# A change to a kernel

A Trainium2 kernel in raw Bass. Each change is traced through the code before it is run; then its result is given, and at the end why.

## The inputs

From the reference program:

~~~python
D_MODEL = 1024
BATCH = 1
SEQ = 256
DEPTH = 2
HEAD_DIM = 64
N_MIXERS = 4
GROUP_HEADS = D_MODEL // HEAD_DIM // N_MIXERS
GROUP_WIDTH = GROUP_HEADS * HEAD_DIM
MIX_WIDTH = N_MIXERS * GROUP_WIDTH
MLA_Q_RANK = 256
MLA_KV_RANK = 128
MLA_NOPE = 64
MLA_ROPE = 32
MLA_V = HEAD_DIM
DIL_CONFIGS = ((128, 1), (512, 4), (2048, 16))
DIFF_QK = HEAD_DIM // 2
DIFF_V = HEAD_DIM
D_FF_DENSE = 2816
N_EXPERTS = 8
TOP_K = 2
D_FF_EXPERT = 3584
N_DENSE = (DEPTH + 1) // 2
N_MOE = DEPTH // 2
ROPE_THETA = 10000.0
NORM_EPS = 1e-6
BLOCK = 128
NEG_INF = -1e30
IN_SIZES = (MLA_Q_RANK, MLA_KV_RANK, MLA_ROPE,
            GROUP_WIDTH, GROUP_WIDTH, GROUP_WIDTH,
            GROUP_WIDTH, GROUP_WIDTH, GROUP_WIDTH, GROUP_HEADS,
            GROUP_WIDTH, GROUP_WIDTH, GROUP_WIDTH)
IN_WIDTH = 2724
kernel_name = 'hybrid_parallel_group_decoder'
_drawn_inputs = setup_inputs
def setup_inputs(seed: int = 0) -> dict:
    key = jax.random.key(seed)
    ks = jax.random.split(key, 24)
    gain = lambda k, shape: 1.0 + _normal(k, shape, 0.01)
    return {
        'x': _normal(ks[0], (BATCH, SEQ, D_MODEL), 1.0),
        'g_mix': gain(ks[1], (DEPTH, D_MODEL)),
        'w_in': _normal(ks[2], (DEPTH, D_MODEL, IN_WIDTH), D_MODEL ** -0.5),
        'b_forget': _normal(ks[3], (DEPTH, GROUP_HEADS), 0.1),
        'g_q_lat': gain(ks[4], (DEPTH, MLA_Q_RANK)),
        'g_kv_lat': gain(ks[5], (DEPTH, MLA_KV_RANK)),
        'w_uq': _normal(ks[6], (DEPTH, MLA_Q_RANK, GROUP_HEADS * (MLA_NOPE + MLA_ROPE)), MLA_Q_RANK ** -0.5),
        'w_ukv': _normal(ks[7], (DEPTH, MLA_KV_RANK, GROUP_HEADS * (MLA_NOPE + MLA_V)), MLA_KV_RANK ** -0.5),
        'lambda_q1': _normal(ks[8], (DEPTH, DIFF_QK), 0.1),
        'lambda_k1': _normal(ks[9], (DEPTH, DIFF_QK), 0.1),
        'lambda_q2': _normal(ks[10], (DEPTH, DIFF_QK), 0.1),
        'lambda_k2': _normal(ks[11], (DEPTH, DIFF_QK), 0.1),
        'g_diff_sub': gain(ks[12], (DEPTH, DIFF_V)),
        'w_out': _normal(ks[13], (DEPTH, MIX_WIDTH, D_MODEL), MIX_WIDTH ** -0.5),
        'g_ffn': gain(ks[14], (DEPTH, D_MODEL)),
        'w_ffn_gate': _normal(ks[15], (N_DENSE, D_MODEL, D_FF_DENSE), D_MODEL ** -0.5),
        'w_ffn_up': _normal(ks[16], (N_DENSE, D_MODEL, D_FF_DENSE), D_MODEL ** -0.5),
        'w_ffn_down': _normal(ks[17], (N_DENSE, D_FF_DENSE, D_MODEL), D_FF_DENSE ** -0.5),
        'w_router': _normal(ks[18], (N_MOE, D_MODEL, N_EXPERTS), D_MODEL ** -0.5),
        'w_exp_gate': _normal(ks[19], (N_MOE, N_EXPERTS, D_MODEL, D_FF_EXPERT), D_MODEL ** -0.5),
        'w_exp_up': _normal(ks[20], (N_MOE, N_EXPERTS, D_MODEL, D_FF_EXPERT), D_MODEL ** -0.5),
        'w_exp_down': _normal(ks[21], (N_MOE, N_EXPERTS, D_FF_EXPERT, D_MODEL), D_FF_EXPERT ** -0.5),
        'g_final': gain(ks[22], (D_MODEL,)),
    }
def setup_inputs(seed=0):
    import zlib
    import numpy as np
    out = dict(_drawn_inputs(seed))
    spreads = {}
    factors = {'g_mix': 3.965,
     'g_q_lat': 8.0,
     'g_kv_lat': 8.0,
     'g_diff_sub': 16.034,
     'g_final': 31.929,
     'g_ffn': 5.279}
    for name, (base, spread) in spreads.items():
        noise = np.random.default_rng([zlib.crc32(name.encode()), seed]).standard_normal(out[name].shape)
        drawn = base * np.exp(spread * noise) if base else spread * noise
        out[name] = jnp.asarray(drawn.astype(out[name].dtype))
    for name, factor in factors.items():
        out[name] = (out[name] * factor).astype(out[name].dtype)
    return out
~~~

## The kernel

This version passes the check below. Parts that the changes do not touch are left out, as marked.

~~~python
import math
from contextlib import ExitStack
import concourse.bass as bass
import numpy as np
from concourse import mybir
F32 = mybir.dt.float32
F32R = mybir.dt.float32r
I32 = mybir.dt.int32
U32 = mybir.dt.uint32
ALU = mybir.AluOpType
ACT = mybir.ActivationFunctionType
AX = mybir.AxisListType
P = 128
D_MODEL, SEQ, DEPTH = 1024, 256, 2
TILES = SEQ // P
KC = D_MODEL // P
HEADS, HEAD_DIM = 4, 64
# ... lines 18 to 22 left out
D_FF, D_FF_EXPERT, EXPERTS = 2816, 3584, 8
# ... lines 24 to 32 left out
NZ = len(Z_COLS)
RING = 7
SLOT = 4096
FW = 512
FF_STEPS = -(-D_FF // FW)
EX_STEPS = D_FF_EXPERT // FW
EX_CHUNKS = 3 * EX_STEPS
# ... lines 40 to 100 left out
def _constants():
    p = np.arange(P)[:, None]
    d1 = P + p - np.arange(SEQ)[None, :]
    count = sum(((d1 >= 0) & (d1 % dil == 0) & (d1 <= win)).astype(int) for win, dil in DIL_CONFIGS)
    parts = [
# ... lines 106 to 114 left out
        ("empty", np.stack([0 * p, SEQ + p, 0 * p], axis=2).repeat(EXPERTS, axis=1).reshape(P, 3 * EXPERTS)),
    ]
    for half in (16, 32):
        inv = np.float32(10000.0) ** (-np.arange(half, dtype=np.float32) / np.float32(half))
        for t in range(TILES):
            ang = (np.arange(P, dtype=np.float32)[:, None] + P * t) * inv[None, :].astype(np.float32)
            parts += [(f"cos{half}_{t}", np.cos(ang)), (f"sin{half}_{t}", np.sin(ang)),
                      (f"nsin{half}_{t}", -np.sin(ang))]
    at = 0
    for name, a in parts:
        CONST[name] = (at, a.shape[1])
        at += a.shape[1]
    return np.ascontiguousarray(np.concatenate([a for _, a in parts], axis=1).astype(np.float32))
CONSTANTS = _constants()
ALL = slice(None)
def plan_chunks(w):
# ... lines 131 to 133 left out
    for l in range(DEPTH):
        for c in range(NZ):
# ... lines 136 to 139 left out
            if c == 2:
                chunks.append([(0, (KC, b - a + HEADS), slice(0, b - a), rows(w["w_in"][l][:, a:b])),
                               (0, (KC, b - a + HEADS), slice(b - a, None),
                                rows(w["w_in"][l][:, FCOL:FCOL + HEADS]))])
            else:
                chunks.append([(0, (KC, b - a), ALL, rows(w["w_in"][l][:, a:b]))])
        for h in range(2):
            chunks.append([(0, (KC, FW), ALL, rows(w["w_out"][l][:, h * FW:(h + 1) * FW]))])
        if l == 0:
            for kind, s in ff_order(FF_STEPS):
                a, b = s * FW, min((s + 1) * FW, D_FF)
                if kind == "d":
                    chunks.append([(0, ((b - a) // P, D_MODEL), ALL, rows(w["w_ffn_down"][0][a:b, :]))])
                else:
                    src = w["w_ffn_gate"] if kind == "g" else w["w_ffn_up"]
                    chunks.append([(0, (KC, b - a), ALL, rows(src[0][:, a:b]))])
    return chunks
def tasks(steps):
    order = ff_order(steps)
    out = {}
    for j in range(steps):
        at = order.index(("u", j))
        for what, n in (("silu", at), ("act", at + 1), ("parts", at + 2)):
            out.setdefault(min(n, len(order) - 1), []).append((what, j))
    return out
def ff_order(steps):
    out = []
    for s in range(steps):
        out += [("g", s), ("u", s)]
        if s:
            out.append(("d", s - 1))
    return out + [("d", steps - 1)]
UNITS = 4
EX_UNITS = 4 * EX_CHUNKS
assert EX_UNITS % UNITS == 0
# ... lines 175 to 179 left out
FF_AT = L_CHUNKS
L1_AT = L_CHUNKS + 3 * FF_STEPS
# ... lines 182 to 185 left out
EX_POS = {c: i for i, c in enumerate(ff_order(EX_STEPS))}
FF_POS = {c: FF_AT + i for i, c in enumerate(ff_order(FF_STEPS))}
HT_BASE = {0: 0, 2: 4, 3: 8}
def tile_half(n, b):
    return divmod(b, 2) if n % 2 else (b % 2, b // 2)
MIXER_CHUNKS = ["Z0", "Z1", "LM", "Z2", "Z3", "Z4", "Z5", "W0", "W1"]
def mixer_chunk(l, name):
# ... lines 193 to 201 stand in the diff
M1_SLOTS = (1, 2, 3, 0)
def slot_plan():
    ff = [FF_SLOTS[k % RING] for k in range(2 * RING)] + [4, 5, 6, 4]
    assert len(ff) == L1_AT - FF_AT
    return [m % RING_A for m in range(L_CHUNKS)] + ff + [M1_SLOTS[m % RING_A] for m in range(L_CHUNKS)]
SLOT_OF = slot_plan()
def chunk_slot(n):
    return SLOT_OF[n] if n < EX_AT else EX_SLOTS[(n - EX_AT) % RING]
def units_through(n):
    if FF_AT <= n < L1_AT:
        kind, s = ff_order(FF_STEPS)[n - FF_AT]
        return FF_UNIT[(kind, s)] + ff_quarters(s)
# ... lines 214 to 217 left out
def build(nc, w, out):
# ... lines 219 to 232 left out
    with ExitStack() as ctx:
        def sb(name, shape, dt=F32):
            return ctx.enter_context(nc.sbuf_tensor(name, shape, dt))
        def sem(name):
            return ctx.enter_context(nc.semaphore(name))
        ps = ctx.enter_context(nc.psum_tensor("ps", [P, 8, 512], F32))
# ... lines 239 to 242 left out
        split = sb("split", [P, UNITS, 2, 1024], F32R)
        hTs = sb("hTs", [P, 2, KC, SEQ], F32R)
        x = sb("x", [P, TILES, D_MODEL])
        hn = sb("hn", [P, TILES, D_MODEL])
        y = hn
        hT = sb("hT", [P, KC, SEQ])
        yTs = hTs
# ... lines 250 to 258 left out
        w_r = sb("w_r", [P, KC, EXPERTS])
# ... lines 260 to 288 left out
        wideT = mx("wideT", [P, 2, HEADS, SEQ])
        pairT = mx("pairT", [P, 2, 2, SEQ])
        E = mx("E", [P, 2, 1024])
        pT = mx("pT", [P, 2, 8, P])
        qA = z[:, :, 0:HEADS * QK_A]
        latn = E[:, :, :].rearrange("p a b -> p (a b)")[:, 0:TILES * 384].rearrange("p (t n) -> p t n", t=TILES)
        latT = pT[:, :, :, :].rearrange("p a b c -> p (a b c)")[:, 0:3 * SEQ].rearrange("p (c n) -> p c n", c=3)
        mixer_mem.close()
# ... lines 297 to 302 stand in the diff
        slots = sb("slots", [P, 2, TILES, EXPERTS])
        slot_f = sb("slot_f", [P, 2, TILES])
        slot_i = sb("slot_i", [P, 2, TILES], U32)
        facts = sb("facts", [P, 2, TILES, 3], U32)
        sel = sb("sel", [P, TILES, SLOTS])
        back_id = sb("back_id", [P, 1 + TILES])
        xgTs = [hTs[:, :, :, :].rearrange("p i c n -> p (i c n)")[:, b * 2 * KC * SLOTS:(b + 1) * 2 * KC * SLOTS].rearrange(
            "p (i c n) -> p i c n", i=2, c=KC) for b in range(2)]
        ex_actTs = [acts[:, :, b * FW:(b + 1) * FW].rearrange("p i (q n) -> p i q n", q=4) for b in range(2)]
        ex_act = [ff_act[:, b * FW:(b + 1) * FW] for b in range(2)]
        xg = hn[:, 0, :]
        ex_out = hn[:, 1, :]
        hn_d = nc.dram_tensor("hn_rows", (SEQ, D_MODEL), F32).ap()
        xy_d = nc.dram_tensor("xy_rows", (SEQ + P, D_MODEL), F32).ap()
# ... lines 317 to 370 left out
        hi_done = sem("hi_done")
        lo_done = sem("lo_done")
        unit_done = sem("unit_done")
        hTh_done = sem("hTh_done")
        hTl_done = sem("hTl_done")
        ff_sd = sem("ff_silu")
        ff_ad = sem("ff_act")
# ... lines 378 to 383 stand in the diff
        empty_done, empty_out = sem("empty_done"), sem("empty_out")
        hn_out, xy_out, xy_again = sem("hn_out"), sem("xy_out"), sem("xy_again")
        sel_done = sem("sel_done")
        slots_done = sem("slots_done")
        slots_out = sem("slots_out")
        meta_in = sem("meta_in")
        xg_in = sem("xg_in")
# ... lines 391 to 406 left out
        def gains(n):
            a = GAIN_AT["g_ffn" if n % 2 else "g_mix"] + (n // 2) * KC
            return g_cols[:, a:a + KC]
# ... lines 410 to 414 left out
        def mixer_part(l, j):
# ... lines 416 to 422 left out
            return n, ks, wid, slot_view(n, 0, (KC, wid))[:, ks[0]:ks[0] + 2, :]
# ... lines 424 to 430 left out
        def ex_unit(u, cols=1024):
            return split[:, u % UNITS, 0, 0:cols], split[:, u % UNITS, 1, 0:cols]
        def as_block(ap, n):
            return ap.rearrange("p (a b) -> p a b", a=n)
        def ff_parts(kind, s):
            n, nq = FF_POS[(kind, s)], ff_quarters(s)
            if kind == "d":
                w_c = slot_view(n, 0, (nq, D_MODEL))
                return [(FF_UNIT[(kind, s)] + q, w_c[:, q:q + 1, :]) for q in range(nq)]
            w_c = slot_view(n, 0, (KC, nq * P))
            return [(FF_UNIT[(kind, s)] + q, w_c[:, :, q * P:(q + 1) * P]) for q in range(nq)]
# ... lines 442 to 453 left out
        def _(sp):
# ... lines 455 to 475 left out
            for name in ("g_mix", "g_ffn"):
                a = GAIN_AT[name]
                first.append((g_rows[a:a + DEPTH * KC, :], w[name].rearrange("l (c p) -> (l c) p", p=P)))
# ... lines 479 to 485 left out
            for dst, src in first:
                sp.dma_start(dst, src).then_inc(first_in, 16)
# ... lines 488 to 499 left out
            for dst, src in small:
                sp.dma_start(dst, src).then_inc(small_in, 16)
# ... lines 502 to 507 left out
            def expert_chunk(i, e, c):
# ... lines 509 to 512 left out
                kind, s = ff_order(EX_STEPS)[c % EX_CHUNKS]
                if kind == "d":
                    dst = slot_view(n, 0, (4, D_MODEL))
                    src = down_w[:, bass.ds(e * FQ + 4 * s, 4), :]
                else:
                    dst = slot_view(n, 0, (KC, FW))
                    src = (gate_w if kind == "g" else up_w)[:, bass.ds(e * KC, KC), s * FW:(s + 1) * FW]
                sp.dma_start(dst, src).then_inc(slot_in[chunk_slot(n)], 16)
# ... lines 521 to 528 left out
            def store(r):
                for t in range(TILES):
                    sp.wait_ge(out_ready, r * TILES + t + 1)
                    sp.dma_start(out[0].rearrange("(t p) d -> p t d", p=P)[:, t, :], hn[:, t, :]).then_inc(stored, 16)
# ... lines 533 to 545 left out
        def _(pool):
# ... lines 547 to 551 left out
            def rsqrt_mean(dst, src, n, width, signal):
                link(pool.tensor_scalar(dst, src, 1.0 / n, EPS, ALU.mult, ALU.add))
                pool.tensor_tensor(dst, dst, half_neg[:, 0:width], ALU.pow).then_inc(signal, 1)
# ... lines 555 to 558 left out
            def rope_b_tile(l, t):
# ... lines 560 to 567 left out
                pool.tensor_tensor(v, a, b, ALU.add).then_inc(rope_b[l], 1)
            def mixer(l):
# ... lines 570 to 583 left out
                for t in range(TILES):
                    pool.wait_ge(z_done[l], 2 * 4 + t + 1)
                    q = z[:, t, QCOL:QCOL + GROUP].rearrange("p (h d) -> p h d", h=HEADS)
                    pool.tensor_scalar(qC[:, t, :, 0:HEAD_DIM], q, HEAD_DIM ** -0.5, None,
                                       ALU.mult).then_inc(augq_done[l], 1)
            def token_rows():
                for t in range(TILES):
                    pool.wait_ge(hn_done, TILES + t + 1)
                    pool.dma_start(hn_d[t * P:(t + 1) * P, :], hn[:, t, :]).then_inc(hn_out, 16)
# ... lines 593 to 610 left out
            def scatter(i):
                r, e = divmod(i, EXPERTS)
                pool.wait_ge(eo_done, 2 * (i + 1))
                pool.indirect_dma_start(xy_d, bass.IndirectOffsetOnAxis(ap=meta[:, r, e, 1:2], axis=0),
                                        ex_out, None, compute_op=ALU.add).then_inc(scattered, 16)
# ... lines 616 to 661 left out
        def _(act):
# ... lines 663 to 667 left out
            def squares(n, t):
                act.activation(hn[:, t, :], x[:, t, :], ACT.Square, accum_out=sumsq[:, n, t:t + 1]).then_inc(sq_done, 1)
            def norm(n):
# ... lines 671 to 675 left out
                if n == 1:
                    for b in range(4):
                        act.wait_ge(hT_ps, 4 * n + b + 1)
                        high(n, b, ps[:, 2 + b % 2, :].rearrange("p (c n) -> p c n", c=4))
                    dense_chunk("g", 0, 2, 4)
                else:
                    act.dma_start(xy_d[SEQ:SEQ + P, :], x[:, 0, :]).then_inc(xy_out, 16)
                    expert_chunk(0, 0, 2, 4)
            def mixer_high(l, j):
# ... lines 685 to 690 left out
                if v >= UNITS:
                    act.wait_ge(unit_done, v + 1 - UNITS)
                act.activation(as_block(ex_unit(v, 2 * wid)[0], 2), src, ACT.Copy).then_inc(hi_done, 1)
            def mixer(l):
                def z_chunk(c, t):
# ... lines 696 to 698 left out
                    else:
                        act.wait_ge(unit_done, mixer_unit(l, 4 * c + 3) + 1)
# ... lines 701 to 703 left out
                    if c == 2:
                        act.activation(z[:, t, FCOL:FCOL + HEADS], ps[:, t, b - a:b - a + HEADS], ACT.Copy, scale=rms)
                    if c == NZ - 1:
                        act.activation(kC[:, t, :, 0:HEAD_DIM], as_block(ps[:, t, 0:GROUP], HEADS), ACT.Copy,
# ... lines 708 to 710 left out
                    act.activation(z[:, t, a:b], ps[:, t, a - first:b - first], ACT.Copy,
# ... lines 712 to 720 left out
                def pt_copy(k, b):
                    act.wait_ge(pt_ps[l], pt_done(k) - pt_batches(k) + b + 1)
                    act.activation(pT[:, k % 2, 4 * b:4 * b + 4, :],
                                   ps[:, 7, :].rearrange("p (b n) -> p b n", b=4),
                                   ACT.Copy).then_inc(pt_ev[l], 1)
                def y_high(n):
# ... lines 727 to 732 left out
                    if step == "YB":
                        act.activation(yTs[:, 0, 2:4, :], bank.rearrange("p (c n) -> p c n", c=2),
                                       ACT.Copy).then_inc(yh_done[l], 1)
                    elif step == "Y0":
                        act.activation(yTs[:, 0, 6:8, tok], src[:, 0:2], ACT.Copy, scale=g_sub[:, l:l + 1])
                        act.activation(yTs[:, 0, 0:2, tok], src[:, 2:4], ACT.Copy).then_inc(yh_done[l], 1)
                    else:
                        act.activation(yTs[:, 0, 4:6, tok], src, ACT.Copy).then_inc(yh_done[l], 1)
                def latent_products(step, t):
                    if step == "LMq":
                        act.wait_ge(lm_ps[l], 2 * t + 1)
                        act.activation(qA[:, t, :], ps[:, LM_BANK[t], 0:HEADS * QK_A], ACT.Copy).then_inc(uq_done[l], 1)
                    else:
                        act.wait_ge(lm_ps[l], 2 * t + 2)
                        kv = ps[:, LM_BANK[t] + 1, :].rearrange("p (h d) -> p h d", h=HEADS)
                        act.activation(kA[:, t, :, 0:NOPE], kv[:, :, 0:NOPE], ACT.Copy)
                        act.activation(vA[:, t, :].rearrange("p (h d) -> p h d", h=HEADS),
                                       kv[:, :, NOPE:], ACT.Copy).then_inc(ukv_done[l], 1)
# ... lines 751 to 781 left out
                    elif step == "N":
                        expert_chunk(0, 0, at[0], at[0] + 1)
            def dense_chunk(kind, s, first=0, last=4):
                n = FF_POS[(kind, s)]
                if first == 0:
                    act.wait_ge(slot_in[chunk_slot(n)], landed[n])
                for v, src in ff_parts(kind, s)[first:last]:
                    if v >= UNITS:
# ... lines 790 to 795 stand in the diff
                                i * EX_LAND + (landed_ex[c % EX_CHUNKS] + (c // EX_CHUNKS) * EX_LAND))
                for u in range(first, last):
                    v = EX_BASE + 4 * c + u
                    act.wait_ge(unit_done, i * EX_UNITS + (v + 1 - UNITS))
                    act.activation(ex_unit(v)[0], ex_part(c, u), ACT.Copy).then_inc(hi_done, 1)
            def high(n, b, src):
                t, half = tile_half(n, b)
                act.activation(hTs[:, 0, 4 * half:4 * half + 4, t * P:(t + 1) * P], src, ACT.Copy).then_inc(hTh_done, 1)
            def high_hT(n, b):
                t, half = tile_half(n, b)
                act.wait_ge(hT_done, HT_BASE[n] + b + 1)
                high(n, b, hT[:, 4 * half:4 * half + 4, t * P:(t + 1) * P])
            def dense_ff():
                after = tasks(FF_STEPS)
                for n, (kind, s) in enumerate(ff_order(FF_STEPS)):
                    if n:
                        dense_chunk(kind, s)
# ... lines 813 to 828 stand in the diff
                if n >= 2:
                    act.wait_ge(actT_ps, n - 1)
                act.activation(ex_act[n % 2], ps[:, 0, :], ACT.Silu).then_inc(silu_done, 1)
            def act_high(n):
                act.wait_ge(actT_ps, n + 1)
                act.activation(ex_actTs[n % 2][:, 0], ps[:, 4 + n % 2, :].rearrange("p (q n) -> p q n", q=4),
                               ACT.Copy).then_inc(acth_done, 1)
            def token_high(i):
                act.wait_ge(xg_ps, i + 1)
                act.activation(xgTs[i % 2][:, 0], xg_bank(), ACT.Copy).then_inc(xgh_done, 1)
            def put_out(i, h):
                if h == 0:
                    act.wait_ge(unit_done, (i + 1) * EX_UNITS + EX_BASE)
# ... lines 842 to 846 left out
                act.activation(ex_out[:, xcols(h)], ps[:, 2 + h, :], ACT.Copy, scale=gate_of(i)).then_inc(eo_done, 1)
            def expert_items(first):
                after = tasks(EX_STEPS)
                last = first + EXPERTS - 1
                for i in range(first, last + 1):
                    for c in range(1, EX_CHUNKS):
# ... lines 853 to 862 left out
                        for what, j in after.get(c, ()):
                            if what == "silu":
                                silu(i * EX_STEPS + j)
                            elif what == "parts" and j < EX_STEPS - 1:
# ... lines 867 to 893 left out
            count = act.value_load(most_i[0:1, 0:1], min_val=0, max_val=SEQ)
# ... lines 895 to 901 left out
        def _(dve):
# ... lines 903 to 907 left out
            def turned(n, b):
# ... lines 909 to 911 left out
                dve.tensor_tensor(hT[:, 4 * half:4 * half + 4, t * P:(t + 1) * P],
                                  ps[:, 2 + b % 2, :].rearrange("p (c n) -> p c n", c=4), g,
                                  ALU.mult).then_inc(hT_done, 1)
            def token_rows(n, t):
                dve.wait_ge(grow_in, 16 if n == 1 else 32)
                dve.wait_ge(rstd_done, TILES * n + t + 1)
                dve.scalar_tensor_tensor(hn[:, t, :], x[:, t, :], rstd[:, n, t:t + 1], g_row[:, :],
                                         ALU.mult, ALU.mult).then_inc(hn_done, 1)
            def norm_ff():
                token_rows(1, 0)
                token_rows(1, 1)
                for b in range(4):
# ... lines 924 to 926 left out
                    low(hTs[:, 1, at[0], at[1]], ps[:, 2 + b % 2, :].rearrange("p (c n) -> p c n", c=4),
                        hTs[:, 0, at[0], at[1]], hTl_done)
# ... lines 929 to 931 left out
            def mixer_low(l, j):
                v = mixer_unit(l, j)
                _, _, wid, src = mixer_part(l, j)
                high, lo = ex_unit(v, 2 * wid)
                dve.wait_ge(hi_done, v + 1)
                low(as_block(lo, 2), src, as_block(high, 2), lo_done)
# ... lines 938 to 948 left out
            def mixer(l):
# ... lines 950 to 952 left out
                def latents():
# ... lines 954 to 968 left out
                    for t in range(TILES):
                        dve.tensor_scalar(latn[:, t, 0:Q_RANK], z[:, t, CQ:CQ + Q_RANK],
                                          lat_r[:, t, 0:1], None, ALU.mult)
                        dve.tensor_scalar(latn[:, t, Q_RANK:], z[:, t, CKV:CKV + KV_RANK],
                                          lat_r[:, t, 1:2], None, ALU.mult).then_inc(lat_done[l], 1)
# ... lines 974 to 989 left out
                def mask(k):
# ... lines 991 to 995 left out
                    dve.scalar_tensor_tensor(e, s, SCALE[g], bc(m, 1, [P, n, nk]), ALU.mult,
                                             ALU.add).then_inc(mask_done[l], 1)
# ... lines 998 to 1016 left out
                def output(k):
# ... lines 1018 to 1021 left out
                    dst = y[:, t, c0:c0 + nh * HEAD_DIM]
# ... lines 1023 to 1038 left out
                def squares_d():
                    dve.wait_ge(y_done[l], D_JOBS)
                    sq = tmp_a[:, :].rearrange("p (t h d) -> p t h d", t=TILES, h=HEADS)
                    link(dve.tensor_tensor(sq, yd, yd, ALU.mult))
                    dve.tensor_reduce(d_ss[:, :], tmp_a[:, :].rearrange("p (h d) -> p h d", h=8), AX.X,
                                      ALU.add).then_inc(d_sq[l], 1)
                def norm_d():
                    dve.wait_ge(d_rs[l], 1)
                    for t in range(TILES):
                        dve.tensor_tensor(yd[:, t], yd[:, t], bc(d_r[:, 4 * t:4 * t + 4], 2, [P, HEADS, HEAD_DIM]),
                                          ALU.mult).then_inc(yd_done[l], 1)
                def y_low(n):
# ... lines 1051 to 1055 left out
                    if step == "YB":
                        low(yTs[:, 1, 2:4, :], bank.rearrange("p (c n) -> p c n", c=2), yTs[:, 0, 2:4, :], bt_done[l])
                    elif step == "Y0":
                        dve.scalar_tensor_tensor(yTs[:, 1, 6:8, tok], src[:, 0:2], g_sub[:, l:l + 1],
                                                 yTs[:, 0, 6:8, tok].bitcast(F32), ALU.mult, ALU.subtract)
                        low(yTs[:, 1, 0:2, tok], src[:, 2:4], yTs[:, 0, 0:2, tok], bt_done[l])
                    else:
                        low(yTs[:, 1, 4:6, tok], src, yTs[:, 0, 4:6, tok], bt_done[l])
                def latents_turned(t):
                    src = batch(BATCH["LT"][t])[:, 0:3 * P].rearrange("p (c n) -> p c n", c=3)
                    a = GAIN_AT["latent"] + 3 * l
                    dve.tensor_tensor(latT[:, :, t * P:(t + 1) * P], src, bc(g_cols[:, a:a + 3], 2, [P, 3, P]),
                                      ALU.mult).then_inc(bt_done[l], 1)
# ... lines 1069 to 1080 left out
                def forget_sums():
                    src = batch(BATCH["CS"][0])[:, 0:TILES * HEADS].rearrange("p (t h) -> p t h", t=TILES)
                    dve.tensor_copy(qC[:, :, :, HEAD_DIM], src)
                    dve.tensor_scalar(kC[:, :, :, HEAD_DIM + 1], src, -1.0, None, ALU.mult).then_inc(bt_done[l], 1)
                def add_out(t, h):
                    if t == 0:
                        dve.wait_ge(w_ps[l], h + 1)
                    else:
                        dve.wait_ge(unit_done, mixer_unit(l, MIX_UNITS - 2 + h) + 1)
                    ins = dve.tensor_tensor(x[:, t, xcols(h)], x[:, t, xcols(h)], ps[:, W_BANK[h][t], :], ALU.add)
# ... lines 1091 to 1148 left out
                    elif step == "X":
                        add_out(*divmod(at[0], 2))
            def low(dst, src, high, signal):
                dve.tensor_tensor(dst, src, high.bitcast(F32), ALU.subtract).then_inc(signal, 1)
            def dense_chunk(kind, s, first=0, last=4):
                for v, src in ff_parts(kind, s)[first:last]:
                    n = src.shape[1]
# ... lines 1156 to 1161 stand in the diff
                    high, lo = ex_unit(v)
                    dve.wait_ge(hi_done, i * EX_UNITS + (v + 1))
                    low(lo, ex_part(c, u), high, lo_done)
            def low_hT(n, b):
                t, half = tile_half(n, b)
                dve.wait_ge(hTh_done, 4 * n + b + 1)
                at = (slice(4 * half, 4 * half + 4), slice(t * P, (t + 1) * P))
                low(hTs[:, 1, at[0], at[1]], hT[:, at[0], at[1]], hTs[:, 0, at[0], at[1]], hTl_done)
            def dense_ff():
                dense_chunk("g", 0, 2, 4)
                after = tasks(FF_STEPS)
                for n, (kind, s) in enumerate(ff_order(FF_STEPS)):
                    if n:
                        dense_chunk(kind, s)
                    for what, j in after.get(n, ()):
# ... lines 1177 to 1189 stand in the diff
                for t in range(TILES):
                    for h in range(2):
                        if (t, h) == (TILES - 1, 1):
                            dve.wait_ge(unit_done, FF_BASE + FF_UNITS)
                        else:
                            dve.wait_ge(ff_ps, 2 * t + h + 1)
                        ins = dve.tensor_tensor(x[:, t, xcols(h)], x[:, t, xcols(h)], ps[:, 4 + 2 * t + h, :], ALU.add)
                    ins.then_inc(x_done, 1)
            def route_tile(t):
                dve.wait_ge(logit_ps, t + 1)
                dve.wait_ge(rstd_done, TILES * 3 + t + 1)
                link(dve.tensor_scalar(logits[:, t, :], ps[:, t, 0:EXPERTS], rstd[:, 3, t:t + 1], None,
                                       ALU.mult))
# ... lines 1203 to 1209 left out
                dve.tensor_tensor(chosen[:, t, :], hot[:, 0, t, :], hot[:, 1, t, :], ALU.add).then_inc(chosen_done, 1)
            def place_tile(t):
                dve.wait_ge(rank_ps, t + 1)
                link(dve.tensor_tensor(place[:, t, :], ps[:, 4 + t, 0:EXPERTS], chosen[:, t, :], ALU.mult))
                dve.tensor_scalar(sel[:, t, :], cst("iota1"), place[:, t, 0:1], None, ALU.is_equal).then_inc(sel_done, 1)
            def slot_facts():
                dve.wait_ge(route_exp, 1)
                for j in range(2):
                    ins = dve.scalar_tensor_tensor(slots[:, j], place[:, :, :], float(EXPERTS),
                                                   bc(cst("iota8_m8"), 1, [P, TILES, EXPERTS]), ALU.mult, ALU.add)
                link(ins)
                for j in range(2):
                    ins = dve.tensor_tensor(slots[:, j], slots[:, j], hot[:, j], ALU.mult)
                link(ins)
                link(dve.tensor_reduce(slot_f[:, :, :], slots[:, :, :, :], AX.X, ALU.add))
# ... lines 1225 to 1228 left out
                link(dve.tensor_scalar(route[:, 2, :], route[:, 1, :], 1.0, None, ALU.add))
                gates = facts[:, :, :, 2].bitcast(F32)
                link(dve.reciprocal(gates[:, 0, :], route[:, 2, :]))
                dve.tensor_tensor(gates[:, 1, :], route[:, 1, :], gates[:, 0, :], ALU.mult).then_inc(slots_done, 1)
# ... lines 1233 to 1246 left out
            def back_rows():
                dve.wait_ge(meta_in, 16 * ROUNDS)
                link(dve.tensor_copy(back_id[:, 0:1], meta[:, 0, LAST_ITEM, 1:2]))
                for t in range(TILES):
                    ins = dve.tensor_scalar(back_id[:, t + 1:t + 2], back_id[:, 0:1], float(1 - P * t), None, ALU.add)
# ... lines 1252 to 1255 left out
            def act_times(n):
                i, j = divmod(n, EX_STEPS)
                dve.wait_ge(silu_done, n + 1)
                dve.wait_ge(unit_done, i * EX_UNITS + EX_BASE + 4 * EX_POS[("u", j)] + 4)
                dve.tensor_tensor(ex_act[n % 2], ex_act[n % 2], ps[:, 1, :], ALU.mult).then_inc(act_done, 1)
            def act_low(n):
                dve.wait_ge(acth_done, n + 1)
                low(ex_actTs[n % 2][:, 1], ps[:, 4 + n % 2, :].rearrange("p (q n) -> p q n", q=4),
                    ex_actTs[n % 2][:, 0], actl_done)
            def token_low(i):
                dve.wait_ge(xgh_done, i + 1)
                low(xgTs[i % 2][:, 1], xg_bank(), xgTs[i % 2][:, 0], xgT_done)
            def expert_items(first):
                after = tasks(EX_STEPS)
                last = first + EXPERTS - 1
                for i in range(first, last + 1):
                    for c in range(1, EX_CHUNKS):
# ... lines 1273 to 1282 left out
                        if "parts" in now:
                            act_low(now["parts"])
# ... lines 1285 to 1290 left out
            def add_last():
                dve.wait_ge(unit_done, EXPERTS * EX_UNITS + EX_BASE)
                dve.wait_ge(scattered, 16 * LAST_ITEM)
                dve.tensor_scalar(ex_out[:, xcols(1)], ps[:, 3, :], gate_of(LAST_ITEM), None, ALU.mult).then_inc(eo_done, 1)
                for t in range(TILES):
                    dve.wait_ge(x_back[t], 16)
                    for h in range(2):
                        dve.wait_ge(back_ps, 2 * t + h + 1)
                        ins = dve.tensor_tensor(x[:, t, xcols(h)], x[:, t, xcols(h)], ps[:, 4 * t + h, :], ALU.add)
                    ins.then_inc(x_done, 1)
            def final_rows(n):
                dve.wait_ge(grow_in, 48)
                for t in range(TILES):
                    dve.wait_ge(rstd_done, TILES * n + t + 1)
                    dve.scalar_tensor_tensor(hn[:, t, :], x[:, t, :], rstd[:, n, t:t + 1], g_row[:, :],
                                             ALU.mult, ALU.mult).then_inc(out_ready, 1)
# ... lines 1307 to 1348 left out
        def _(pe):
# ... lines 1350 to 1369 left out
            def three(dst, a, b, first, last):
                for i, (ia, ib) in enumerate(((0, 0), (0, 1), (1, 0))):
                    ins = pe.matmul(dst, a[ia], b[ib], start=(first and i == 0), stop=(last and i == 2))
                return ins
            def mixer(l):
# ... lines 1375 to 1383 left out
                def z_unit(j, tiles=range(TILES)):
                    c, u = divmod(j, 4)
                    ks, wid, parts = mixer_parts(j)
# ... lines 1387 to 1389 left out
                    for t in tiles:
# ... lines 1391 to 1401 left out
                        elif t == TILES - 1:
                            ins.then_inc(unit_done, 1)
                def w_unit(j):
                    h, _ = W_UNITS[j - 4 * NZ]
                    ks, _, parts = mixer_parts(j)
# ... lines 1407 to 1415 left out
                    ins.then_inc(unit_done, 1)
                def w_end(t):
                    pe.wait_ge(bt_done[l], BATCH["YC"][t] + 1)
                    for h in range(2):
                        ks, _, parts = mixer_parts(4 * NZ + 6 + h)
                        y_times_w(h, t, ks, parts).then_inc(unit_done if t else w_ps[l], 1)
# ... lines 1422 to 1575 left out
            def dense_ff():
                pe.wait_ge(hTl_done, 8)
                def down(q, t, h, parts, first, last):
                    a = q * SEQ + t * P
                    return three(ps[:, 4 + 2 * t + h, :], [acts[:, i, a:a + P] for i in range(2)],
                                 [p[:, xcols(h)] for p in parts], first, last)
                def last_down(nq):
                    units = []
                    for q in range(nq):
                        v = FF_UNIT[("d", FF_STEPS - 1)] + q
                        pe.wait_ge(lo_done, v + 1)
                        units.append(ex_unit(v))
                    for t in range(TILES):
                        for h in range(2):
                            for q, parts in enumerate(units):
                                ins = down(q, t, h, parts, False, q == nq - 1)
                                if (t, h) == (TILES - 1, 1):
                                    ins.then_inc(unit_done, 1)
                            if (t, h) != (TILES - 1, 1):
                                ins.then_inc(ff_ps, 1)
                for kind, s in ff_order(FF_STEPS):
# ... lines 1597 to 1606 stand in the diff
                    for q in range(nq):
                        v = FF_UNIT[(kind, s)] + q
                        pe.wait_ge(lo_done, v + 1)
                        parts = ex_unit(v)
                        if kind == "d":
                            for t in range(TILES):
# ... lines 1613 to 1623 stand in the diff
                for t in range(TILES):
                    pe.wait_ge(hT_done, HT_BASE[3] + 2 * t + 2)
                    for k in range(KC):
                        ins = pe.matmul(ps[:, t, 0:EXPERTS], hT[:, k, t * P:(t + 1) * P], w_r[:, k, :],
                                        start=(k == 0), stop=(k == KC - 1))
                    ins.then_inc(logit_ps, 1)
                for t in range(TILES):
# ... lines 1631 to 1634 left out
            def first_tokens():
                pe.wait_ge(hn_done, 2 * TILES)
                pe.wait_ge(sel_done, TILES)
                for c in range(KC):
                    for t in range(TILES):
                        ins = pe.matmul(xg_bank()[:, c, :], hn[:, t, c * P:(c + 1) * P], sel[:, t, :],
# ... lines 1641 to 1644 left out
            def turn_tokens(i):
                pe.wait_ge(xg_in, i * 16)
                pe.wait_ge(xgT_done, i)
                for c in range(KC):
# ... lines 1649 to 1654 left out
            def product(i, kind, j):
                n, bank = i * EX_STEPS + j, 0 if kind == "g" else 1
                if n:
                    pe.wait_ge(silu_done if kind == "g" else act_done, n)
                for u in range(4):
                    parts = unit(i, EX_POS[(kind, j)], u)
                    for k in range(2):
                        ins = three(ps[:, bank, :], [xgTs[i % 2][:, h, 2 * u + k, :] for h in range(2)],
                                    [p[:, k * FW:(k + 1) * FW] for p in parts],
                                    u == 0 and k == 0, u == 3 and k == 1)
                    ins.then_inc(unit_done, 1)
# ... lines 1666 to 1672 left out
            def down(i, j, quarters):
# ... lines 1674 to 1679 left out
                for q in quarters:
                    parts = unit(i, EX_POS[("d", j)], q)
                    for h in range(2):
                        ins = three(ps[:, 2 + h, :], [ex_actTs[n % 2][:, p, q, :] for p in range(2)],
                                    [p[:, xcols(h)] for p in parts],
                                    j == 0 and q == 0, j == EX_STEPS - 1 and q == 3)
                    ins.then_inc(unit_done, 1)
            def expert_items(first):
                after = tasks(EX_STEPS)
                last = first + EXPERTS - 1
                for i in range(first, last + 1):
                    pe.wait_ge(xgT_done, i + 1)
                    for c, (kind, s) in enumerate(ff_order(EX_STEPS)):
                        if c == TURN_AT and i < last:
                            turn_tokens(i + 1)
                        if kind == "d" and s == EX_STEPS - 2:
# ... lines 1696 to 1698 left out
                        elif kind == "d":
                            down(i, s, range(4))
                        else:
                            product(i, kind, s)
# ... lines 1703 to 1724 left out
            count = pe.value_load(most_i[0:1, 0:1], min_val=0, max_val=SEQ)
# ... lines 1726 to 1733 left out
GAIN_AT = {"g_mix": 0, "g_ffn": DEPTH * KC, "latent": 2 * DEPTH * KC, "g_diff_sub": 2 * DEPTH * KC + 3 * DEPTH}
GAIN_ROWS = 2 * DEPTH * KC + 4 * DEPTH
# ... lines 1736 to 1750 left out
~~~

## The check

Each version is built for the chip and then run in the instruction-level simulator with its race detector on. The run must end, and the outputs must be finite and agree with the reference within bounds. A version can fail by a data race, a semaphore race, a deadlock, NaN or inf, wrong values, a read of memory that it has not written, or a refusal by the build. The simulator fills memory that was never written with NaN and refuses most reads of bytes that still belong to an earlier tile.

## Change 1, to the kernel above

~~~diff
--- before.py
+++ after.py
@@ -193,9 +193,12 @@
     return (L1_AT if l else 0) + MIXER_CHUNKS.index(name)
 def mixer_unit(l, j):
     return (M1_BASE if l else 0) + j
+def ff_sums(s, q):
+    return 4 * s + q + 1
 def ff_quarters(s):
     return min(4, (D_FF - s * FW) // P)
 FF_UNIT = {c: FF_BASE + sum(ff_quarters(s) for _, s in ff_order(FF_STEPS)[:i]) for i, c in enumerate(ff_order(FF_STEPS))}
+FF_SUM_AT = {FF_UNIT[(kind, s)] + q + ff_quarters(s): (kind, s, q) for kind, s in ff_order(FF_STEPS) if kind != "d" for q in range(ff_quarters(s))}
 RING_A = 4
 FF_SLOTS = (1, 2, 4, 5, 6, 3, 0)
 EX_SLOTS = (2, 3, 4, 5, 6, 0, 1)
@@ -297,6 +300,9 @@
         ring_b = sb("ring_b", [P, RING - RING_A, SLOT])
         acts = sb("acts", [P, 2, 4 * SEQ], F32R)
         ff_act = sb("ff_act", [P, 4 * SEQ])
+        ff_gate = sb("ff_gate", [P, 4 * SEQ])
+        ff_up = hn[:, 0, :]
+        ff_acts = (ff_act, ff_gate)
         chosen = sb("chosen", [P, TILES, EXPERTS])
         place = sb("place", [P, TILES, EXPERTS])
         place_2 = sb("place_2", [P, TILES, 1])
@@ -378,6 +384,8 @@
         ff_ah = sem("ff_ah")
         ff_al = sem("ff_al")
         ff_ps = sem("ff_ps")
+        ff_gs, ff_us = sem("ff_gate_sum"), sem("ff_up_sum")
+        ff_gr, ff_ur = sem("ff_gate_rest"), sem("ff_up_rest")
         logit_ps, top_done, route_exp, chosen_done = sem("logit_ps"), sem("top_done"), sem("route_exp"), sem("chosen_done")
         rank_ps, count_ps, count_done = sem("rank_ps"), sem("count_ps"), sem("count_done")
         grow_in = sem("grow_in")
@@ -790,6 +798,16 @@
                         act.wait_ge(unit_done, v + 1 - UNITS)
                     dst = ex_unit(v, src.shape[1] * src.shape[2])[0]
                     act.activation(as_block(dst, src.shape[1]), src, ACT.Copy).then_inc(hi_done, 1)
+                    if v in FF_SUM_AT:
+                        product_rest(*FF_SUM_AT[v])
+            def product_rest(kind, s, q):
+                act.wait_ge(unit_done, FF_UNIT[(kind, s)] + q + 1)
+                if kind == "g" and s >= 2:
+                    act.wait_ge(ff_al, s - 1)
+                elif kind == "u" and s:
+                    act.wait_ge(ff_ad, s)
+                dst = (ff_acts[s % 2] if kind == "g" else ff_up)[:, q * SEQ:(q + 1) * SEQ]
+                act.activation(dst, ps[:, q, SEQ:2 * SEQ], ACT.Copy).then_inc(ff_gr if kind == "g" else ff_ur, 1)
             def expert_chunk(i, c, first=0, last=4):
                 if first == 0:
                     act.wait_ge(slot_in[chunk_slot(EX_AT + c)],
@@ -813,16 +831,13 @@
                     for what, j in after.get(n, ()):
                         nq = ff_quarters(j)
                         if what == "silu":
-                            act.wait_ge(unit_done, FF_UNIT[("g", j)] + nq)
-                            if j:
-                                act.wait_ge(ff_al, j)
-                            act.activation(ff_act[:, 0:nq * SEQ].rearrange("p (b n) -> p b n", n=512),
-                                           ps[:, 0:nq // 2, :], ACT.Silu).then_inc(ff_sd, 1)
+                            act.wait_ge(ff_gs, ff_sums(j, nq - 1))
+                            act.activation(ff_acts[j % 2][:, 0:nq * SEQ], ff_acts[j % 2][:, 0:nq * SEQ], ACT.Silu).then_inc(ff_sd, 1)
                         elif what == "parts":
                             act.wait_ge(ff_ad, j + 1)
                             if j:
                                 act.wait_ge(unit_done, FF_UNIT[("d", j - 1)] + ff_quarters(j - 1))
-                            act.activation(acts[:, 0, 0:nq * SEQ], ff_act[:, 0:nq * SEQ], ACT.Copy).then_inc(ff_ah, 1)
+                            act.activation(acts[:, 0, 0:nq * SEQ], ff_acts[j % 2][:, 0:nq * SEQ], ACT.Copy).then_inc(ff_ah, 1)
             def silu(n):
                 i, j = divmod(n, EX_STEPS)
                 act.wait_ge(unit_done, i * EX_UNITS + EX_BASE + 4 * EX_POS[("g", j)] + 4)
@@ -1156,6 +1171,12 @@
                     high, lo = ex_unit(v, n * src.shape[2])
                     dve.wait_ge(hi_done, v + 1)
                     low(as_block(lo, n), src, as_block(high, n), lo_done)
+                    if v in FF_SUM_AT:
+                        product_sum(*FF_SUM_AT[v])
+            def product_sum(kind, s, q):
+                dve.wait_ge(ff_gr if kind == "g" else ff_ur, ff_sums(s, q))
+                dst = (ff_acts[s % 2] if kind == "g" else ff_up)[:, q * SEQ:(q + 1) * SEQ]
+                dve.tensor_tensor(dst, dst, ps[:, q, 0:SEQ], ALU.add).then_inc(ff_gs if kind == "g" else ff_us, 1)
             def expert_chunk(i, c, first=0, last=4):
                 for u in range(first, last):
                     v = EX_BASE + 4 * c + u
@@ -1177,13 +1198,12 @@
                         nq = ff_quarters(j)
                         if what == "act":
                             dve.wait_ge(ff_sd, j + 1)
-                            dve.wait_ge(unit_done, FF_UNIT[("u", j)] + nq)
-                            dve.tensor_tensor(ff_act[:, 0:nq * SEQ].rearrange("p (b n) -> p b n", n=512),
-                                              ff_act[:, 0:nq * SEQ].rearrange("p (b n) -> p b n", n=512),
-                                              ps[:, 2:2 + nq // 2, :], ALU.mult).then_inc(ff_ad, 1)
+                            dve.wait_ge(ff_us, ff_sums(j, nq - 1))
+                            dve.tensor_tensor(ff_acts[j % 2][:, 0:nq * SEQ], ff_acts[j % 2][:, 0:nq * SEQ], ff_up[:, 0:nq * SEQ],
+                                              ALU.mult).then_inc(ff_ad, 1)
                         elif what == "parts":
                             dve.wait_ge(ff_ah, j + 1)
-                            low(acts[:, 1, 0:nq * SEQ], ff_act[:, 0:nq * SEQ], acts[:, 0, 0:nq * SEQ], ff_al)
+                            low(acts[:, 1, 0:nq * SEQ], ff_acts[j % 2][:, 0:nq * SEQ], acts[:, 0, 0:nq * SEQ], ff_al)
                 mixer_low(1, 0)
                 mixer_low(1, 1)
                 dve.wait_ge(x_done, 2)
@@ -1597,10 +1617,6 @@
                     nq = ff_quarters(s)
                     if kind == "d":
                         pe.wait_ge(ff_al, s + 1)
-                    elif kind == "g" and s:
-                        pe.wait_ge(ff_sd, s)
-                    elif s:
-                        pe.wait_ge(ff_ad, s)
                     if (kind, s) == ("d", FF_STEPS - 1):
                         last_down(nq)
                         continue
@@ -1613,11 +1629,16 @@
                                 for h in range(2):
                                     ins = down(q, t, h, parts, s == 0 and q == 0, False)
                         else:
-                            first = 0 if kind == "g" else 2
-                            dst = ps[:, first + q // 2, (q % 2) * SEQ:(q % 2 + 1) * SEQ]
+                            if kind == "u":
+                                pe.wait_ge(ff_gs, ff_sums(s, q))
+                            elif s:
+                                pe.wait_ge(ff_us, ff_sums(s - 1, q))
+                            high, lo = parts
                             for k in range(KC):
-                                ins = three(dst, [p[:, k * P:(k + 1) * P] for p in parts],
-                                            [hTs[:, i, k, :] for i in range(2)], k == 0, k == KC - 1)
+                                pe.matmul(ps[:, q, :].rearrange("p (i n) -> p i n", i=2), high[:, k * P:(k + 1) * P],
+                                          hTs[:, :, k, :], start=(k == 0), stop=False)
+                                ins = pe.matmul(ps[:, q, 0:SEQ], lo[:, k * P:(k + 1) * P], hTs[:, 0, k, :],
+                                                start=False, stop=(k == KC - 1))
                         ins.then_inc(unit_done, 1)
             def router():
                 pe.wait_ge(small_in, SMALL_IN)
~~~

### Trace

1. The hunks in order.
 - Tables: adds `ff_sums(s, q)` and `FF_SUM_AT`, which maps a unit number to an earlier product.
 - SBUF: adds `ff_gate` [P, 1024] F32 (4 KiB per partition), `ff_up` as a view of `hn[:, 0, :]`, and the pair `ff_acts`.
 - Semaphores: adds `ff_gs`, `ff_us`, `ff_gr`, `ff_ur`.
 - ScalarE `dense_chunk`: adds `product_rest`, which copies `ps[:, q, 256:512]` to SBUF.
 - ScalarE `dense_ff`: silu in place in SBUF, and the part copy from `ff_acts[j % 2]`.
 - VectorE `dense_chunk`: adds `product_sum`, which adds `ps[:, q, 0:256]`.
 - VectorE `dense_ff`: the gate product and the low part read `ff_acts` and `ff_up`.
 - TensorE: drops the `ff_sd` and `ff_ad` waits.
 - TensorE: each product owns bank q (0 to 3), with two matmuls per k and new waits on `ff_gs`/`ff_us`.

2. Tables. `FF_STEPS` = 6. `ff_quarters` is 4 for s = 0..4, and (2816-2560)/128 = 2 for s = 5. The order is g0 u0 g1 u1 d0 g2 u2 d1 g3 u3 d2 g4 u4 d3 g5 u5 d4 d5. Unit offsets from `FF_BASE` are g0 0, u0 4, g1 8, u1 12, d0 16, g2 20, u2 24, d1 28, g3 32, u3 36, d2 40, g4 44, u4 48, d3 52, g5 56, u5 58, d4 60, d5 64, for a total of 66.
 Do keys collide, or miss a product? g0 lands on 4..7, u0 on 8..11, g1 on 12..15, u1 on 16..19, g2 on 24..27, u2 on 28..31, up to g4 on 48..51, u4 on 52..55, g5 on 58..59, u5 on 60..61. All are distinct and all are real units. The early calls `dense_chunk("g", 0, 2, 4)` touch offsets 2 and 3, which are no keys.

3. Arithmetic of the new product. The stationary operand is `high[:, k*P:(k+1)*P]`, 128 columns. The moving operand `hTs[:, :, k, :]` is [P, 2, 256], 512 columns, and the output is one 2 KiB bank viewed [P, 2, 256]. After eight k, the left half holds high·high plus low·high and the right half holds high·low. These are the pairs (0,0), (1,0), (0,1) of `three`.
 Does the k = 0 start damage anything? The Trainium skill's PSUM page says a first matmul clears the written bits of its whole bank. This one writes both halves itself, so the following `lo` matmul with `start=False` finds set bits on the left and adds. No other group lives in the bank.
 No matmul that writes the right half has `stop=True`. The same page gives the last flag no observable effect and allows a synchronised read of a partial sum. The sums are right.

4. Operand legality. ScalarE reads F32 PSUM into F32 SBUF. `product_sum` has one PSUM and one SBUF input. The gate product has two SBUF inputs, both starting at partition 0. Both matmul operands are F32R, and N = 512 fits one bank.

5. Semaphore counts. `product_sum` is the only incrementer of `ff_gs` and `ff_us`, in order of s and then q. Step 5 gives 21 and 22, and `ff_sums(5, 1)` = 22, so the short step agrees. `ff_gr` and `ff_ur` count the same way on ScalarE. `act.wait_ge(ff_gs, ff_sums(j, nq - 1))` therefore asks for 4, 8, 12, 16, 20, 22.

6. First trips, looking for a cycle.
 - u0 q0 (offset 4): ScalarE splits it after unit 0 is done, then `product_rest("g",0,0)` waits for `unit_done` of g0 q0 and copies. VectorE does the low part, waits `ff_gr` 1, adds, and raises `ff_gs` to 1. TensorE's u0 q0 waits for exactly that 1.
 - g1 q0 (offset 8): the copy of u0 q0 has no `ff_ad` wait. The sum raises `ff_us` to 1, and g1 q0 waits `ff_us` 1.
 - At n = 2 VectorE multiplies step 0 (`ff_sd` 1, `ff_us` 4, `ff_ad` 1). At n = 3 ScalarE takes parts 0 before silu 1.
 Nothing waits on a later item of its own queue.

7. Middle trips. At n = 4 (d0), `product_rest("u",1,q)` waits `ff_ad` 1, which was raised at n = 2. At n = 6 (u2), `product_rest("g",2,q)` waits `ff_al` 1, raised at n = 3. At n = 9 (u3) it waits `ff_al` 2, raised at n = 5. TensorE reaches g3 behind d1, which needs `ff_al` 2, already there. The one-step lag always points backward.

8. Short last trip. At offset 58 (u5 q0), `product_rest("g",5,0)` waits for unit 56 and `ff_al` 4, raised at n = 11. Unit 56 needs `lo_done` for 56 and `ff_us` 17, raised at d3. At offset 60, `product_rest("u",5,0)` waits for unit 58 and `ff_ad` 5 (n = 13). Unit 58 waits `ff_gs` 21, raised by VectorE at offset 58. Act 5 falls at n = 16 and waits `ff_us` 22. Parts 5 falls at n = 17, after `ff_ad` 6 and d4. No cycle.

9. PSUM bank order. Can ScalarE, VectorE and TensorE meet in bank q? ScalarE reads after `unit_done`; VectorE reads after ScalarE's `ff_gr`/`ff_ur`; TensorE overwrites after VectorE's `ff_gs`/`ff_us`. That is a full chain per bank. g5 reuses banks 0 and 1 after `ff_us` 17 and 18.
 At the start, g0 now writes banks 2 and 3, which carried norm 1's transposes. `pe.wait_ge(hTl_done, 8)` covers the four low reads, each of which follows its high read. Down sums stay in banks 4 to 7.

10. Buffer reuse. Is `ff_up` overwritten while the product still reads it? `act.wait_ge(ff_ad, s)` waits for step s-1's multiply. Is `ff_acts[s % 2]` overwritten under `low`? `act.wait_ge(ff_al, s - 1)` waits for step s-2, and `ff_al` follows ScalarE's own part copy through `ff_ah`.
 Same-engine reads on VectorE are semaphored: the multiply waits `ff_us`, and `low` waits `ff_ah`, which follows `ff_ad`. Silu's in-place read follows `ff_gs`.

11. `hn[:, 0, :]` as `ff_up`. The normalised rows sit there until TensorE transposes them. The first `ff_up` write waits for the unit of u0 q0, behind the transposes on TensorE, whose matmuls complete in order. The next writer, `squares(2, 0)`, consumes the x made after down 5, which follows `ff_al` 6 and hence the last read of `ff_up`. The gap closes at both ends.

12. `ff_gate` placement. It is allocated after `mixer_mem.close()` and may cover mixer memory. Layer 0's attention data feeds x before the FFN, and layer 1's normed data follows x. Any constant fills inside mixer tensors, or early layer-1 fills, stand in lines left out, as do the sizes needed for a space total; neither shows a fault.

13. Forecast. Every product is copied, summed and consumed in one semaphore chain, and the short step's counts agree. The riskiest new access is the overwrite of bank q by the following product, closed by `pe.wait_ge(ff_gs, ff_sums(s, q))` and its `ff_us` twin. What remains is the unseen layout around `ff_gate`. A pass is expected.

Verdict before the run: it passes the check (chance of passing: 80 in 100).

### Result

The version passed the check. It also gave the right result on a Trainium2 chip.

## Why change 1 passed

A near version deadlocked:

~~~text
DeadlockException: Deadlock detected!
simulate(): machine quiescent with 53 timeline(s) still parked — deadlock:
  core 0 I-11613: parked on SemWait { wait: SyncWait { sync_type: semaphore, id: 202, ant_name: Some("ff_gate_sum"), wait_mode: sem_ge_imm, wait_value: Some(21), wait_reg: None }, receive_overhead_ns: 29 }
  core 0 I-1
~~~

From that version to this one:

~~~diff
--- before.py
+++ after.py
@@ -199,5 +199,5 @@
     return min(4, (D_FF - s * FW) // P)
 FF_UNIT = {c: FF_BASE + sum(ff_quarters(s) for _, s in ff_order(FF_STEPS)[:i]) for i, c in enumerate(ff_order(FF_STEPS))}
-FF_SUM_OF = {FF_UNIT[(kind, s)] + q: (kind, s, q) for kind, s in ff_order(FF_STEPS) if kind != "d" for q in range(ff_quarters(s))}
+FF_SUM_AT = {FF_UNIT[(kind, s)] + q + ff_quarters(s): (kind, s, q) for kind, s in ff_order(FF_STEPS) if kind != "d" for q in range(ff_quarters(s))}
 RING_A = 4
 FF_SLOTS = (1, 2, 4, 5, 6, 3, 0)
@@ -799,6 +799,6 @@
                     dst = ex_unit(v, src.shape[1] * src.shape[2])[0]
                     act.activation(as_block(dst, src.shape[1]), src, ACT.Copy).then_inc(hi_done, 1)
-                    if v - UNITS in FF_SUM_OF:
-                        product_rest(*FF_SUM_OF[v - UNITS])
+                    if v in FF_SUM_AT:
+                        product_rest(*FF_SUM_AT[v])
             def product_rest(kind, s, q):
                 act.wait_ge(unit_done, FF_UNIT[(kind, s)] + q + 1)
@@ -1172,6 +1172,6 @@
                     dve.wait_ge(hi_done, v + 1)
                     low(as_block(lo, n), src, as_block(high, n), lo_done)
-                    if v - UNITS in FF_SUM_OF:
-                        product_sum(*FF_SUM_OF[v - UNITS])
+                    if v in FF_SUM_AT:
+                        product_sum(*FF_SUM_AT[v])
             def product_sum(kind, s, q):
                 dve.wait_ge(ff_gr if kind == "g" else ff_ur, ff_sums(s, q))
~~~

The rule, from the code: each engine runs its queue in order, so an item that a wait needs, directly or through another engine, must stand ahead of that wait when both are in one queue. The tightest place is step 5, which has two quarters. After chunk u5 (n = 15) ScalarE waits `act.wait_ge(ff_gs, ff_sums(j, nq - 1))`, that is 22, and TensorE's u5 q0 waits `ff_gs` 21.

The passing table keys each product at `FF_UNIT[(kind, s)] + q + ff_quarters(s)`. The g5 copies and sums therefore sit at unit offsets 58 and 59, inside u5, ahead of that silu wait.

The near version used `v - UNITS`, a lag of four. Offsets 56 and 57 then came up at 60 and 61, inside d4 (n = 16). ScalarE reached silu 5 at n = 15 and waited for 22, which needed its own later `product_rest("g", 5, q)`. VectorE's sums wait for those copies, and TensorE's u5 q0 waits for 21. The message names `ff_gate_sum` with value 21, which fits TensorE's wait. The parked engine is not printed, but no other printed wait on `ff_gs` asks for 21: ScalarE's ask for 4, 8, 12, 16, 20 and 22. For four-quarter steps both lags are four. The near version on the chip: not run.

The trace in hindsight. Step 8 decided it: with two quarters, unit 58 waits `ff_gs` 21, "raised by VectorE at offset 58", and the recount agrees (g5 at 56 to 57, keys 58 to 59).

It left one wait unwalked: silu 5 at n = 15, which needs `ff_gs` 22. Step 5 lists that value but does not place it after the offset-59 sum; this is the wait that the near version could not pass.

Steps 11 and 12 lean partly on left-out lines: how `squares(2, 0)` is ordered, and the layout around `ff_gate`. The simulator pass and the right chip result settle those doubts for this version.

To carry over. When work is moved to a fixed lag of units in an in-order queue, walk the short last step, where the lag can exceed the chunk, and check that every wait after that chunk still has its increment ahead of it.
